# A change to a kernel

A Trainium2 kernel in raw Bass. Each change is traced through the code before it is run; then its result is given, and at the end why.

## The inputs

From the reference program:

~~~python
D_MODEL = 1024
BATCH = 1
SEQ = 256
DEPTH = 1
HEAD_DIM = 64
BLOCK_Q = 128
N_SB_HEADS = 4
DIL_PATTERNS = ((128, 1), (512, 4), (2048, 16))
N_DIL_GROUPS = len(DIL_PATTERNS)
N_DIL_HEADS = 4
N_FOX_HEADS = 4
N_DIFF_HEADS = 4
DIFF_QK_DIM = HEAD_DIM // 2
N_BRANCH = 4
BRANCH_WIDTH = 4 * HEAD_DIM
D_FF = 4 * D_MODEL
RMS_EPS = 1e-6
N_ALIBI = N_DIL_GROUPS * N_DIL_HEADS + N_DIFF_HEADS
SB_W = N_SB_HEADS * HEAD_DIM
DIL_W = N_DIL_GROUPS * N_DIL_HEADS * HEAD_DIM
FOX_W = N_FOX_HEADS * HEAD_DIM
DIFF_QK_W = N_DIFF_HEADS * 2 * DIFF_QK_DIM
DIFF_V_W = N_DIFF_HEADS * HEAD_DIM
GATE_W = N_BRANCH * D_MODEL
SPLIT_SIZES = (SB_W,) * 3 + (DIL_W,) * 3 + (FOX_W,) * 3 + (N_FOX_HEADS,) + (DIFF_QK_W, DIFF_QK_W, DIFF_V_W) + (GATE_W,)
D_IN = sum(SPLIT_SIZES)
SPLIT_OFFSETS = tuple(sum(SPLIT_SIZES[:i + 1]) for i in range(len(SPLIT_SIZES) - 1))
DEPTH_2 = 2
N_A_LAYERS = DEPTH_2 // 2
N_B_LAYERS = DEPTH_2 - N_A_LAYERS
RET_HEADS = 4
RET_CHUNK = 128
NSA_HEADS = 16
def setup_inputs(seed=0):
    out = dict(first_inputs(seed))
    for name, value in second_inputs(seed + 1).items():
        if name != "x":
            out[name + "_2"] = value
    return out
def setup_inputs(seed=0):
    import zlib
    import numpy as np
    out = dict(_drawn_inputs(seed))
    spreads = {}
    factors = {'lambda_q2': 3.128, 'lambda_k2': 2.994}
    for name, (base, spread) in spreads.items():
        noise = np.random.default_rng([zlib.crc32(name.encode()), seed]).standard_normal(out[name].shape)
        drawn = base * np.exp(spread * noise) if base else spread * noise
        out[name] = __import__('jax').numpy.asarray(drawn.astype(out[name].dtype))
    for name, factor in factors.items():
        out[name] = (out[name] * factor).astype(out[name].dtype)
    return out
~~~

## The kernel

This version passes the check below. Parts that the changes do not touch are left out, as marked.

~~~python
from contextlib import ExitStack
import numpy as np
import concourse.bass as bass
from concourse import mybir
F32 = mybir.dt.float32
F32R = mybir.dt.float32r
ALU = mybir.AluOpType
ACT = mybir.ActivationFunctionType
AX_X = mybir.AxisListType.X
P = 128
SEQ = 256
D = 1024
# ... lines 13 to 73 left out
def nsa_work_banks():
    uses, freed = {}, [("norm_lo", 28 + 2 * KT)] * 4
    n = 0
    for stage, b in NSA_STEPS:
        uses[stage, b] = []
        for j in range(3 if b in NSA_BIG else 1):
# ... lines 80 to 82 left out
            elif stage == "T":
                freed[n % 4] = ("n_pt", NSA_TURNS[b] + j + 1)
            elif stage == "PV":
                freed[n % 4] = ("y_sum", int(b[1]) + 1)
            elif stage == "turn":
# ... lines 88 to 134 left out
def build(nc, io):
    with ExitStack() as ctx:
# ... lines 137 to 367 left out
        def product_w(pe, c, g, ah, al, k0, nk, total, ready=None, at=0, last=True, toks=(0, 1), mid=None, second=False):
# ... lines 369 to 372 left out
            for t in toks:
# ... lines 374 to 389 left out
                elif k0 + nk == total:
# ... lines 391 to 414 left out
        def wide_unit(engine, name, cg, t):
# ... lines 416 to 420 left out
            elif t == 0:
# ... lines 422 to 668 left out
            post(3)
        @block.scalar
        def _(act):
            a = nc.scalar
            norm_act_squares(act, 0, lambda t: [(x_in[t], 16)])
            split_hi(act, 0)
            act.wait_ge(const_in, 16 * 2)
            norm_act_hi(act, 0, 0, 0, hh)
            for c in range(1, AHEAD):
                split_hi(act, c)
            def forget_act():
                act.wait_ge(dve_step, 2)
                a.activation(lam[:, 2:4], lam[:, 0:2], ACT.Exp).then_inc(act_step, 1)
                act.wait_ge(f_in, 1)
                a.activation(fz[:, 1], fz[:, 0], ACT.Abs).then_inc(f_e, 1)
                act.wait_ge(f_e, 1)
                a.activation(fz[:, 1], fz[:, 1], ACT.Exp, scale=-1.0).then_inc(f_e, 1)
                act.wait_ge(f_e, 2)
                a.activation(fz[:, 1], fz[:, 1], ACT.Ln, bias=1.0).then_inc(f_e, 1)
            def q_out(p):
                g = GROUP["qkv"] + 3 * p
                act.wait_ge(mm_done, 3 * p + 1)
                bank = acc[g % 2]
                if p < 5:
                    wait(act, scores_done, p - 1)
                    a.activation(q_n[:, p % 2].rearrange("p s n -> p (s n)"), bank[:], ACT.Copy,
                                 scale=-(HD ** -0.5) if p else HD ** -0.5).then_inc(acc_out[g % 2], 1)
                    return
                act.wait_ge(q_zero, 2)
                for comp in range(2):
                    for h in range(2):
                        rows = slice(HD * h + 32 * comp, HD * h + 32 * comp + 32)
                        ins = a.activation(q_n[rows, (p + comp) % 2].rearrange("p s n -> p (s n)"), bank[rows, :], ACT.Copy,
                                           scale=-(32 ** -0.5))
                ins.then_inc(acc_out[g % 2], 1)
            def v_out(p):
                g = GROUP["qkv"] + 3 * p + 2
                act.wait_ge(mm_done, 3 * p + 3)
                wait(act, pv_done, p - 3)
                a.activation(v_n[:, p % 4].rearrange("p t n -> p (t n)"), acc[g % 2][:], ACT.Copy).then_inc(acc_out[g % 2], 1)
            def sticks_log():
                t = pt_n[:].rearrange("p a n -> p (a n)")
                act.wait_ge(probs_max, 8)
                a.activation(t, s_0[:], ACT.Abs).then_inc(sb_l, 1)
                act.wait_ge(sb_l, 1)
                a.activation(t, t, ACT.Exp, scale=-1.0).then_inc(sb_l, 1)
                act.wait_ge(sb_l, 2)
                a.activation(t, t, ACT.Ln, bias=1.0).then_inc(sb_l, 1)
            def sticks_exp():
                act.wait_ge(sb_e, 1)
                a.activation(s_0[:], s_0[:], ACT.Exp).then_inc(probs_ready, 1)
            def exps(b):
                s = s_n[ATT_SLOT[b]]
                for n, (t, h) in enumerate(NSA_ROWS):
                    act.wait_ge(probs_max, 8 * b + n + 1)
                    w = P * (t + 1)
                    lo = h * P if t == 0 else 512 + h * SEQ
                    ins = a.activation(s[:, lo:lo + w], s[:, lo:lo + w], ACT.Exp, scale=-1.0,
                                       bias=negmax[:, b, 4 * t + h:4 * t + h + 1],
                                       accum_out=rowsum[:, b, 4 * t + h:4 * t + h + 1])
                ins.then_inc(probs_ready, 1)
            def pt_out(b):
                banks = att_banks("T", b)
                wait(act, pv_done, b)
                for j in range(3):
                    act.wait_ge(probs_turned, 3 * b + j + 1)
                    a.activation(pt_n[:, j, :], banks[j], ACT.Copy).then_inc(pt_ready, 1)
            def ys_hi_out(n):
                act.wait_ge(pv_done, (1, 4, 5)[n])
                a.activation(ysh1[:, 2 * n:2 * n + 2, :].rearrange("p s n -> p (s n)"), aux[:, (4, 5, 4)[n], :], ACT.Copy
                             ).then_inc(ys_hi, 1)
            for p in range(6):
                split_hi(act, 3 * p + 3)
                if p == 5:
                    pt_out(3)
                    split_hi(act, 3 * p + 4)
                    q_out(p)
                    pt_out(4)
                else:
                    q_out(p)
# ... lines 749 to 756 stand in the diff
                split_hi(act, 3 * p + 5)
                if p == 0:
                    sticks_log()
                elif p < 5:
                    exps(p)
                else:
                    ys_hi_out(1)
                if p == 3:
                    act.wait_ge(sb_c, 1)
                    a.activation(small[:, 2:5, :], small[:, 2:5, :], ACT.Exp).then_inc(act_step, 1)
                v_out(p)
                if p == 1:
                    pt_out(0)
                if p == 4:
                    pt_out(2)
            def gate_out(c):
                n = c - START["gates"]
                g = n + GROUP["gates"]
                wait(act, mm_done, c + 1)
                a.activation(gate[:, bass.ds((n * 2).value, 2), :].rearrange("p k n -> p (k n)"), acc[g.mod(2)][:],
                             ACT.Sigmoid).then_inc(acc_out[g.mod(2)], 1)
            c = START["gates"]
            ys_hi_out(2)
            split_hi(act, c + 3)
            exps(5)
            exps(6)
            split_hi(act, c + 4)
            gate_out(At(c))
            pt_out(5)
            gate_out(At(c + 1))
            split_hi(act, c + 5)
            gate_out(At(c + 2))
            pt_out(6)
            split_hi(act, c + 6)
            gate_out(At(c + 3))
            with act.Fori(0, 3) as it:
                for s in range(4):
                    cc = At(c + 4 + s, 4, it)
                    split_hi(act, cc + 3)
                    gate_out(cc)
            act.wait_ge(ys_turned, 1)
            a.activation(ysh1[:, 6:8, :].rearrange("p s n -> p (s n)"), att_banks("Y", 0)[0], ACT.Copy).then_inc(ys_hi, 1)
            split_hi(act, START["branch"] + 3)
            for j in range(4):
                if j < 3:
                    split_hi(act, START["branch"] + j + 4)
                act.wait_ge(mix_ready, j + 1)
                a.activation(hh[:, 2 * j:2 * j + 2, :], gate[:, 2 * j:2 * j + 2, :], ACT.Copy).then_inc(norm_hi, 1)
            for i in range(4):
                split_hi(act, START["out"] + i + 3)
            def norm(n, extra, slot, dst, x_waits):
                norm_act_squares(act, n, x_waits)
                hi_part(n, slot, dst)
            def hi_part(n, slot, dst):
                m = n
                for k in range(KT):
                    if k % 2 == 0:
                        act.wait_ge(turned, 4 * m + k // 2 + 1)
                    a.activation(dst[:, k, :], aux[:, k // 2, (k % 2) * SEQ:(k % 2 + 1) * SEQ], ACT.Copy,
                                 scale=gains[:, slot, k:k + 1]).then_inc(norm_hi, 1)
            def x_after(name):
                g = GROUP[name] + GROUP_COUNT[name] - 1
                return lambda t: [(acc_out[g % 2], g // 2 + 1), (acc_out[(g - 1) % 2], (g - 1) // 2 + 1)]
            norm(1, 4, 1, hh, x_after("out"))
            def hid1_hi(n, s, tile):
                wait(act, sq_ready, n + 1)
                a.activation(hid1h[:, tile, :], r1[:, s % 2, 1], ACT.Copy).then_inc(hid_hi, 1)
            for s in range(4):
                split_hi(act, START["up"] + s + 3)
                if s:
                    hid1_hi(At(s - 1), s - 1, slice(2 * s - 2, 2 * s))
            with act.Fori(0, 3) as it:
                for s in range(4):
                    split_hi(act, At(START["up"] + 4 + s + 3, 4, it))
                    n = At(3 + s, 4, it)
                    hid1_hi(n, 3 + s, bass.ds((n * 2).value, 2))
            split_hi(act, START["down"] + 3)
            hid1_hi(At(15), 15, slice(30, 32))
            def down_squares(cg, t):
                cols = slice(cg * WW, (cg + 1) * WW)
# ... lines 837 to 1031 left out
            exps_of("s3")
            turned_out("w2")
            stage_hi(13)
            exps_of("w3")
            stage_hi(14)
            turned_out("s3")
            hidden_k()
            stage_hi(15)
            exps_of("cA")
            turned_out("w3")
            hidden_v()
            turned_out("cA")
            exps_of("cB")
            turned_out("cB")
            ys_hi_of(0)
            ys_hi_of(1)
            stage_hi(16)
            ys_hi_of(2)
            ys_hi_of(3)
            stage_hi(17)
            post(2, "nsa_out", (2, 2), nsq, 1)
            norm(4, 0, 5, hh, lambda t: [(post_done, 2 * TT + t + 1)])
            ffn_act(1)
            post(3, "ffn_out_1", (6, 5), fjunk, 1)
        @block.vector
        def _(dve):
            v = nc.vector
            steps = [0]
            def chain(ins):
                steps[0] += 1
                ins.then_inc(dve_step, 1)
                dve.wait_ge(dve_step, steps[0])
            dve.wait_ge(const_in, 16 * 2)
            norm_dve_scale(dve, 0)
            split_lo(dve, 0)
            norm_dve_lo(dve, 0, 0, hl, hh)
            for c in range(1, AHEAD):
                split_lo(dve, c)
            dve.wait_ge(strip_mm, 1)
            v.tensor_scalar(stripsb[:], aux[0:16, 5, 0:384], -1.0, None, ALU.mult).then_inc(strip_out, 1)
            dve.wait_ge(table_in, 16 * 6)
            chain(v.tensor_tensor(lamp[:], lams[:, 0:4:2, :], lams[:, 1:4:2, :], ALU.mult))
            chain(v.tensor_reduce(lam[:, 0:2], lamp[:], AX_X, ALU.add))
            v.tensor_copy(wfh[:], w_f[:]).then_inc(wf_ready, 1)
            dve.wait_ge(wf_ready, 1)
            v.tensor_tensor(wfl[:], w_f[:], wfh[:].bitcast(F32), ALU.subtract).then_inc(wf_ready, 1)
            def forget_z():
                dve.wait_ge(f_done, 1)
                v.tensor_scalar(fz[:, 0], aux[0:4, 4, 0:SEQ], b_f[:, 0:1], -1.0, ALU.add, ALU.mult).then_inc(f_in, 1)
            def forget_sums():
                dve.wait_ge(f_e, 3)
                chain(v.scalar_tensor_tensor(fz[:, 0], fz[:, 0], 0.0, fz[:, 1], ALU.max, ALU.add))
                chain(v.tensor_tensor_scan(cum[:, 1], fz[:, 0], fz[:, 0], 0.0, ALU.add, ALU.max))
                v.tensor_scalar(cum[:, 0], cum[:, 1], -1.0, None, ALU.mult).then_inc(cum_out, 1)
                dve.wait_ge(act_step, 1)
                chain(v.tensor_tensor(lam[:, 4:5], lam[:, 2:3], lam[:, 3:4], ALU.subtract))
                chain(v.tensor_scalar(lam[:, 5:6], lam[:, 4:5], LAMBDA_INIT, -1.0, ALU.add, ALU.mult))
            def k_out(p):
                g = GROUP["qkv"] + 3 * p + 1
                dve.wait_ge(mm_done, 3 * p + 2)
                wait(dve, scores_done, p - 1)
                v.tensor_copy(k_n[:, p % 2].rearrange("p s n -> p (s n)"), acc[g % 2][:]).then_inc(acc_out[g % 2], 1)
            def sticks_take():
                dve.wait_ge(scores_done, 1)
                dve.wait_ge(bias_in[0], 16)
                banks, bias = att_banks("S", 0), bias_b[:, 0]
                v.tensor_tensor(s_0[:, 0:512].rearrange("p (h n) -> p h n", h=4), banks[0].rearrange("p (h n) -> p h n", h=4),
                                bias[:, :, P:SEQ], ALU.add).then_inc(probs_max, 4)
                for h in range(2):
                    rows = s_0[:, 512:1536].rearrange("p (s h n) -> p s h n", s=2, h=2)[:, :, h, :]
                    v.tensor_tensor(rows, banks[1 + h].rearrange("p (s n) -> p s n", s=2),
                                    bias.rearrange("p (s h) n -> p s h n", h=2)[:, :, h, :], ALU.add).then_inc(probs_max, 2)
            def sticks_between():
                t = pt_n[:].rearrange("p a n -> p (a n)")
                dve.wait_ge(sb_l, 3)
                chain(v.scalar_tensor_tensor(t, s_0[:], 0.0, t, ALU.max, ALU.add))
                for tt in range(TT):
                    for h in range(4):
                        w = P * (tt + 1)
                        lo = h * P if tt == 0 else 512 + h * SEQ
# ... lines 1112 to 1117 stand in the diff
                dve.wait_ge(bias_in[0], 16 * 3)
                dve.wait_ge(pv_done, 1)
                diagonal = pt_n[:].rearrange("p a n -> p (a n)")[:, 0:4 * SEQ].rearrange("p (a n) -> p a n", n=P)
                chain(v.tensor_tensor(diagonal, s_0[:, 0:4 * SEQ].rearrange("p (a n) -> p a n", n=P),
                                      ident[:].rearrange("p (a n) -> p a n", a=1).broadcast_to([P, 8, P]), ALU.mult))
                chain(v.tensor_reduce(cq[:].rearrange("p h t -> p (h t)"), diagonal, AX_X, ALU.add))
                for t in range(TT):
                    for h in range(4):
                        w = P * (t + 1)
                        lo = h * P if t == 0 else 512 + h * SEQ
                        ins = v.scalar_tensor_tensor(fox_bias[:, lo:lo + w], s_0[:, h * SEQ:h * SEQ + w], cq[:, h, t:t + 1],
                                                     bias_b[:, 0, h, SEQ - w:SEQ], ALU.subtract, ALU.add)
                ins.then_inc(fox_ready, 1)
            def scores_in(b):
                dve.wait_ge(scores_done, b + 1)
                banks, s = att_banks("S", b), s_n[ATT_SLOT[b]]
                if b == 4:
                    dve.wait_ge(fox_ready, 1)
                    dve.wait_ge(probs_turned, 3)
                else:
                    n = min(b, 5)
                    dve.wait_ge(bias_in[n % 2], 16 * (n // 2 + 1))
                    if b > 4:
                        dve.wait_ge(probs_turned, 3 * (b - 3))
                    bias = bias_b[:, n % 2]
                for t, h in NSA_ROWS:
                    w = P * (t + 1)
                    lo = h * P if t == 0 else 512 + h * SEQ
                    src = banks[0][:, h * P:(h + 1) * P] if t == 0 else banks[1 + h % 2][:, (h // 2) * SEQ:(h // 2 + 1) * SEQ]
                    add = fox_bias[:, lo:lo + w] if b == 4 else bias[:, h, SEQ - w:SEQ]
                    v.tensor_tensor_reduce(s[:, lo:lo + w], src, add, 1.0, 3.0e38, ALU.add, ALU.min,
                                           accum_out=negmax[:, b, 4 * t + h:4 * t + h + 1]).then_inc(probs_max, 1)
            def scale(b, c):
                s = s_n[ATT_SLOT[b]]
                for lo, w, cc in ((0, P, c[:, 0:4]), (512, SEQ, c[:, 4:8])):
                    p = s[:, lo:lo + 4 * w].rearrange("p (h n) -> p h n", h=4)
                    v.tensor_tensor(p, p, cc.rearrange("p (h a) -> p h a", a=1).broadcast_to([P, 4, w]), ALU.mult
                                    ).then_inc(scaled, 1)
            def ys_lo_out(n):
                dve.wait_ge(ys_hi, n + 1)
                if n == 0:
                    dve.wait_ge(cum_io, 16)
                    dve.wait_ge(strip_io, 16)
                v.tensor_tensor(ysl1[:, 2 * n:2 * n + 2, :].rearrange("p s n -> p (s n)"), aux[:, (4, 5, 4)[n], :],
                                ysh1[:, 2 * n:2 * n + 2, :].rearrange("p s n -> p (s n)").bitcast(F32), ALU.subtract
                                ).then_inc(ys_lo, 1)
            def per_row(c):
                return c.rearrange("p (t h a) -> p t h a", t=2, a=1).broadcast_to([P, 2, 4, HD])
            def og_of(i):
                return og[:, i].rearrange("p t (h d) -> p t h d", h=4)
            def diff_out(b):
                dve.wait_ge(pv_done, b + 1)
                o_bank = aux[:, ATT_Y[b], :].rearrange("p (t h d) -> p t h d", t=2, h=4)
                chain(v.reciprocal(coef[:, b, :], rowsum[:, b, :]))
                if b == 6:
                    chain(v.tensor_scalar(coef[:, 7, :], coef[:, 6, :], lam[:, 5:6], None, ALU.mult))
                v.tensor_tensor(og_of(b - 5), o_bank, per_row(coef[:, 5 if b == 5 else 7, :]), ALU.mult).then_inc(o_out, 1)
            def dilated_shift():
                m = small[:, 0, :]
                dve.wait_ge(probs_max, 32)
                chain(v.tensor_tensor(small[:, 1, :], negmax[:, 1, :], negmax[:, 2, :], ALU.min))
                chain(v.tensor_tensor(m, small[:, 1, :], negmax[:, 3, :], ALU.min))
                for i in range(3):
                    ins = v.tensor_tensor(small[:, 2 + i, :], m, negmax[:, 1 + i, :], ALU.subtract)
                ins.then_inc(sb_c, 1)
            def dilated_coef():
                dve.wait_ge(probs_ready, 4)
                dve.wait_ge(act_step, 2)
                for i in range(3):
                    ins = v.tensor_tensor(small[:, 5 + i, :], small[:, 2 + i, :], rowsum[:, 1 + i, :], ALU.mult)
                chain(ins)
                chain(v.tensor_tensor(small[:, 5, :], small[:, 5, :], small[:, 6, :], ALU.add))
                chain(v.tensor_tensor(small[:, 5, :], small[:, 5, :], small[:, 7, :], ALU.add))
                chain(v.reciprocal(small[:, 6, :], small[:, 5, :]))
                for i in range(3):
                    ins = v.tensor_tensor(coef[:, i, :], small[:, 2 + i, :], small[:, 6, :], ALU.mult)
                chain(ins)
            def forget_scale():
                dve.wait_ge(probs_ready, 5)
                chain(v.reciprocal(coef[:, 4, :], rowsum[:, 4, :]))
                scale(4, coef[:, 4, :])
            def differential():
                dve.wait_ge(o_out, 2)
                chain(v.tensor_tensor(og[:, 2], og[:, 0], og[:, 1], ALU.add))
                chain(v.tensor_tensor(og[:, 0], og[:, 2], og[:, 2], ALU.mult))
                v.tensor_reduce(small[:, 1, :], og_of(0).rearrange("p t h d -> p (t h) d"), AX_X, ALU.add).then_inc(ro_sq, 1)
                chain(v.tensor_tensor(og_of(1), og_of(2), diff_g[:].rearrange("p (a b d) -> p a b d", a=1, b=1)
                                      .broadcast_to([P, 2, 4, HD]), ALU.mult))
                dve.wait_ge(ro_r, 1)
                chain(v.tensor_scalar(small[:, 3, :], small[:, 2, :], 1.0 - LAMBDA_INIT, None, ALU.mult))
                v.tensor_tensor(ysd[:].rearrange("p t (h d) -> p t h d", h=4), og_of(1), per_row(small[:, 3, :]), ALU.mult).then_inc(ys_ready, 1)
            for p in range(6):
                split_lo(dve, 3 * p + 3)
# ... lines 1211 to 1218 stand in the diff
                if p == 3:
# ... lines 1220 to 1240 stand in the diff
                if p == 5:
                    ys_lo_out(1)
            c = START["gates"]
            ys_lo_out(2)
            split_lo(dve, c + 3)
            scores_in(6)
            split_lo(dve, c + 4)
            split_lo(dve, c + 5)
            diff_out(5)
            split_lo(dve, c + 6)
            diff_out(6)
            differential()
            with dve.Fori(0, 3) as it:
                for s in range(4):
                    split_lo(dve, At(c + 7 + s, 4, it))
            dve.wait_ge(ys_hi, 4)
            v.tensor_tensor(ysl1[:, 6:8, :].rearrange("p s n -> p (s n)"), att_banks("Y", 0)[0],
                            ysh1[:, 6:8, :].rearrange("p s n -> p (s n)").bitcast(F32), ALU.subtract).then_inc(ys_lo, 1)
            def mix_lo(j):
                dve.wait_ge(norm_hi, KT + j + 1)
                v.tensor_tensor(hl[:, 2 * j:2 * j + 2, :], gate[:, 2 * j:2 * j + 2, :],
                                hh[:, 2 * j:2 * j + 2, :].bitcast(F32), ALU.subtract).then_inc(norm_lo, 1)
            for j in range(4):
                for n in range(4):
                    if n in (1, 3):
                        split_lo_half(dve, START["branch"] + j + 3, n // 2)
                    m = 4 * j + n
                    if n < 3:
                        dve.wait_ge(branch_done, 3 * j + n + 1)
                    else:
                        dve.wait_ge(mm_done, START["branch"] + j + 1)
                    if m == 0:
                        group_out(dve, GROUP["gates"] + 14)
                        group_out(dve, GROUP["gates"] + 15)
                    gg = gate[:, n * KT + 2 * j:n * KT + 2 * j + 2, :].rearrange("p k n -> p (k n)")
                    v.tensor_tensor(gg, gg, branch_bank(m), ALU.mult).then_inc(branch_out, 1)
                    if n == 1 and j:
                        mix_lo(j - 1)
            dve.wait_ge(mix_sum, 8)
            dve.wait_ge(branch_out, 16)
            v.tensor_tensor(gate[:, 6:8, :], gate[:, 6:8, :], gate[:, 3 * KT + 6:3 * KT + 8, :], ALU.add).then_inc(mix_ready, 1)
            mix_lo(3)
            def add_to_x(name, per):
                c0, g0 = START[name], GROUP[name]
                for cg in range(2):
                    for i in range(per):
                        split_lo(dve, c0 + per * cg + i + 3)
                    for t in range(TT):
                        g = g0 + 2 * cg + t
                        wide_unit(dve, name, cg, t)
                        xs = x[:, t, cg * WW:(cg + 1) * WW]
                        v.tensor_tensor(xs, xs, acc[g % 2][:], ALU.add).then_inc(acc_out[g % 2], 1)
            def lo_part(slot, dst, hi, before):
                for k in range(KT):
                    if k % 2 == 0:
                        dve.wait_ge(norm_hi, before + k + 2)
                    v.scalar_tensor_tensor(dst[:, k, :], aux[:, k // 2, (k % 2) * SEQ:(k % 2 + 1) * SEQ],
                                           gains[:, slot, k:k + 1], hi[:, k, :].bitcast(F32),
                                           ALU.mult, ALU.subtract).then_inc(norm_lo, 1)
            add_to_x("out", 2)
            norm_dve_scale(dve, 1)
            lo_part(1, hl, hh, 12)
            with dve.Fori(0, 4) as it:
                for s in range(4):
                    c = At(START["up"] + s, 4, it)
                    n = At(s, 4, it)
                    g = At(GROUP["up"] + 2 * s, 8, it)
                    rr = r1[:, s % 2, 0]
                    split_lo_half(dve, c + 3, 0)
                    wait(dve, sub_done, n + (SPLIT["up"] + 1))
                    join(rr[:, 0], g)
                    split_lo_half(dve, c + 3, 1)
                    wait(dve, mm_done, c + 1)
                    join(rr[:, 1], g + 1)
                    group_out(dve, g)
                    group_out(dve, g + 1)
                    wait(dve, hid_lo, n + 1)
                    v.scalar_tensor_tensor(r1[:, s % 2, 1], rr, 0.0, rr, ALU.max, ALU.mult).then_inc(sq_ready, 1)
            def down_part(cg, t):
                cols = slice(cg * WW, (cg + 1) * WW)
# ... lines 1321 to 1625 left out
        def _(pe):
# ... lines 1627 to 1971 left out
            def values_of(b):
# ... lines 1973 to 1987 left out
                if kind == 0:
                    if i == 0:
                        pe.wait_ge(gate_ready, 1)
                    elif i > 1:
# ... lines 1992 to 2116 left out
def lay_out(a):
# ... lines 2118 to 2158 left out
    for name in NSA_CHUNKS:
        if name in kv_at:
            ch.append(k_tiles(kv, CW * kv_at[name]))
        elif name[0] == "q":
# ... lines 2163 to 2206 left out
~~~

## The check

Each version is built for the chip and then run in the instruction-level simulator with its race detector on. The run must end, and the outputs must be finite and agree with the reference within bounds. A version can fail by a data race, a semaphore race, a deadlock, NaN or inf, wrong values, a read of memory that it has not written, or a refusal by the build. The simulator fills memory that was never written with NaN and refuses most reads of bytes that still belong to an earlier tile. The race detector takes semaphore waits and drains, with what follows from them, as order. Queue order serves between TensorE's matmuls and transposes, except in the row-tile case below; on another engine it does not order a compute instruction's write after an earlier compute instruction's read, whatever the distance. It also counts as data races, when nothing orders them, two engines on one PSUM bank and 32-partition quadrant, reads included; two matmuls from different row tiles of one tiling mode into one bank and quadrant; and two Pool instructions in which different Q7 cores both read or both write the same 16 partitions, the cores being counted from each operand's start partition. A wait on an engine's compute instruction covers its earlier compute instructions. Most reads of SBUF or PSUM bytes last written under another tensor's name are refused, padding included.

## Change 1, to the kernel above

~~~diff
--- before.py
+++ after.py
@@ -749,8 +749,8 @@
                     split_hi(act, 3 * p + 4)
                 if p == 1:
                     sticks_exp()
+                if p == 2:
                     forget_act()
-                if p == 2:
                     ys_hi_out(0)
                 if p == 4:
                     pt_out(1)
@@ -1112,6 +1112,7 @@
                         seg = t[:, lo:lo + w][:, ::-1]
                         ins = v.tensor_tensor_scan(seg, seg, seg, 0.0, ALU.add, ALU.max)
                 chain(ins)
+                k_out(1)
                 v.tensor_tensor(s_0[:], s_0[:], t, ALU.subtract).then_inc(sb_e, 1)
             def forget_bias():
                 dve.wait_ge(cum_in, 16)
@@ -1211,8 +1212,6 @@
                 if p == 1:
                     forget_z()
                     sticks_between()
-                if p == 2:
-                    forget_sums()
                 if p == 4:
                     dilated_coef()
                     scale(1, coef[:, 0, :])
@@ -1220,21 +1219,25 @@
                     forget_bias()
                 if p == 5:
                     forget_scale()
-                if p < 2:
+                if p in (0, 3):
                     k_out(p)
                 split_lo(dve, 3 * p + 4)
+                if p == 1:
+                    scores_in(p)
                 if p == 2:
+                    forget_sums()
+                if p == 3:
                     ys_lo_out(0)
                 if p == 4:
                     scale(2, coef[:, 1, :])
-                if p > 1:
+                if p in (2, 4, 5):
                     k_out(p)
                 split_lo(dve, 3 * p + 5)
                 if p == 4:
                     scale(3, coef[:, 2, :])
                 if p == 0:
                     sticks_take()
-                else:
+                elif p > 1:
                     scores_in(p)
                 if p == 3:
                     dilated_shift()
~~~

### Trace

1. Hunks in order.
   - ScalarE: `forget_act()` moves from p == 1 (after `sticks_exp()`) to p == 2 (before `ys_hi_out(0)`). It touches `lam`, `fz`, `dve_step`, `act_step`, `f_in`, `f_e`.
   - `sticks_between`: `k_out(1)` is inserted between `chain(ins)` and the subtract that raises `sb_e`. It touches `acc`, `k_n[:, 1]`, `acc_out`, `mm_done`.
   - VectorE: `forget_sums()` at p == 2 moves from before to after `split_lo(10)`.
   - VectorE: `k_out(3)` moves ahead of `split_lo(13)`; `scores_in(1)` moves ahead of `split_lo(8)`; `ys_lo_out(0)` moves from p == 2 to p == 3 (aux bank 4, `ysl1`).

2. Is every call still made once? `k_out`: p = 0 and 3 early, 1 inside `sticks_between`, 2, 4 and 5 late, so six. `scores_in`: 1 at its new place, 2 to 5 by `elif p > 1`. `forget_sums` and `ys_lo_out(0)` run once each. `k_out` is defined before `sticks_between`, and no operand changes.

3. VectorE order now:
   - p=0: lo 3, k0, lo 4, lo 5, `sticks_take`.
   - p=1: lo 6, `forget_z`, scans, k1, subtract, lo 7, scores 1, lo 8.
   - p=2: lo 9, lo 10, `forget_sums`, k2, lo 11, scores 2.
   - p=3: lo 12, `forget_bias`, k3, lo 13, `ys_lo_out(0)`, lo 14, scores 3, shift.

4. Can `k_out(1)` stall `sb_e` for ever? It needs `mm_done` 5, that is chunk 4. Chunk 4's low split is done at p=0, and its bank is the one chunk 2 used, freed by `v_out(0)`. ScalarE issues that after `sticks_log`, which needs only `probs_max` 8. `wait(dve, scores_done, p - 1)` asks for 0. The remaining danger is TensorE turning the stick probabilities before chunk 4. That position is left out; `pt_out(0)` drains them only after `exps(1)` and `v_out(1)`, so nothing printed puts the turn that early.

5. Does `k_out(1)` disturb its surroundings? The scans end with `chain(ins)`, which waits, so `t` is complete before the subtract. `k_out` does not use `chain`, so `steps` keeps its numbers. Its `acc_out` increment is for group 4 of its bank, after group 2's by `v_out(0)` and before the later groups', whose products need that bank emptied. The increment order is kept.

6. Does `scores_in(1)` ahead of `split_lo(8)` form a cycle? It needs `scores_done` 2. Suppose TensorE computed scores 1 only after chunk 7. Chunk 7 reuses chunk 5's accumulator bank, freed by `v_out(1)`, which ScalarE issues after `exps(1)`, which waits for `probs_max` 16 from `scores_in(1)`. The passing version would then hang as well, so scores 1 precedes chunk 7 and needs split 6 at most. Split 8 is not needed.

7. `forget_act` at p=2: `dve_step` 2 and `f_in` 1 were raised earlier on VectorE. It follows `split_hi(9)`, `q_out(2)` (`mm_done` 7, `scores_done` 1) and `split_hi(10)`. Before these stand `exps(1)`, `v_out(1)` and `pt_out(0)`, which VectorE has served by the end of its p=1. VectorE reaches `dve.wait_ge(f_e, 3)` after lo 10, and ScalarE needs nothing later from VectorE to arrive there. `act_step` 1 still comes before the p == 3 increment, so the waits for 1 and 2 keep their meaning.

8. Is a later `cum_out` harmful? Its DMA queue is left out; whether weight loads stand behind that wait cannot be read. On printed lines, `forget_bias` waits `cum_in` 16 at p=3, after `forget_sums` on the same queue.

9. `ys_lo_out(0)` reads bank 4 later. Could TensorE overwrite it? The next printed tenant is the one read at `pv_done` 5, by `ys_hi_out(2)`. That product needs `pt_out(4)` at p=5; ScalarE gets there after `exps(3)`, which waits `probs_max` 32, raised by `scores_in(3)` after `ys_lo_out(0)`. A wait on an engine's compute instruction covers its earlier compute instructions, so the read is ordered. Its own waits are met: `ys_hi` 1 comes from ScalarE's p=2, and `cum_io` follows `cum_out`. `ysl1` has no printed reader before the branch products.

10. `k_out(3)` before lo 13 needs `mm_done` 11, chunk 10, with split 10 done. Chunk 10's bank waits for `v_out(2)`, after `exps(2)`, served by `scores_in(2)` at p=2. `wait(dve, scores_done, p - 1)` protects `k_n[:, 1]` from scores 1. No cycle appears.

11. Weighing: no printed line yields a race or lost increment. The riskiest new access is the late bank 4 read, closed by `probs_max` through `exps(3)`. The residual risk is a deadlock through left-out TensorE or DMA order, around `k_out(1)` or `cum_out`. The forecast is a pass.

Verdict before the run: it passes the check (chance of passing: 77 in 100).

### Result

The version passed the check. It also gave the right result on a Trainium2 chip.

## Why change 1 passed

A near version deadlocked:

~~~text
DeadlockException: Deadlock detected!
simulate(): machine quiescent with 18 timeline(s) still parked — deadlock:
  Core 0: DVE waits for PL, PL waits for DVE.
  The program has branches, so an instruction said to be still to come may never run.
  Core 0: DVE is stuck at I-2095 (EventSemaphore, just before kernel.py:1162): cum_io (Sem152) is 0 and must be >= 16. PL I-145 (DMACopy, kernel.py:526) would add 16, but PL is stuck at it.
  Core 0: PL is stuck at I-145 (DMACopy, kernel.py:526): cum_out (Sem151) is 0 and must be >= 1. DVE I-2102 (TensorScalarPtr, kernel.py:1085) would add 1, but comes 4 instructions after I-2095, where DVE is stuck.
  Core 0: ACT is stuck at I-640 (Activation
~~~

From that version to this one:

~~~diff
--- before.py
+++ after.py
@@ -1226,6 +1226,7 @@
                     scores_in(p)
                 if p == 2:
+                    forget_sums()
+                if p == 3:
                     ys_lo_out(0)
-                    forget_sums()
                 if p == 4:
                     scale(2, coef[:, 1, :])
~~~

The place where the near version broke is VectorE's order around `forget_sums()` and `ys_lo_out(0)`. `ys_lo_out(0)` executes `dve.wait_ge(cum_io, 16)`. The message shows that PL I-145, a DMACopy, would add that 16 and itself needs `cum_out` at 1. The one printed producer of `cum_out` is in `forget_sums`: `v.tensor_scalar(cum[:, 0], ...).then_inc(cum_out, 1)`.

The near version called `ys_lo_out(0)` before `forget_sums()`, both at p == 2. DVE stopped at I-2095 on `cum_io`, PL stopped at I-145 on `cum_out`, and the increment sat in I-2102, 4 instructions behind I-2095: a cycle of two engines. ACT's stop at I-640 is likely a consequence; the message is cut there.

In this version `if p == 2:` runs `forget_sums()`, and `if p == 3:` runs `ys_lo_out(0)`. The increment thus precedes the wait that depends on it. The kernel before the change had the same protection: `forget_sums()` ran before `split_lo(10)` and `ys_lo_out(0)` after it.

The deciding rule, from the message and the code, is that an engine stopped at a wait does not reach an increment later in its own stream.

The trace in hindsight. The forecast was right. Steps 3 and 9 carry it: step 3 lists `forget_sums` in p=2 and `ys_lo_out(0)` in p=3, and step 9 says "cum_io follows cum_out". The two are never joined into the cycle that the swapped order makes, and step 11 calls the bank 4 read the riskiest new access and names a deadlock around `cum_out` only as a residual risk.

"needs only `probs_max` 8" holds apart from `sticks_log`'s own `sb_l` increments. Step 9 calls its waits met without naming `strip_io` 16, whose producer is left out.

Steps 4, 6, 7, 8 and 9 rest partly on left-out TensorE, split or DMA code. The pass settles that `k_out(1)` and the later `cum_out` make no deadlock in the simulator; the chip run separately gave the right result.

To carry over. When calls are moved within one engine's stream, follow each wait through the other engine's DMA to the increment it depends on, and check that this increment stands earlier in the same stream, as `cum_out` in `forget_sums` must before `cum_io` in `ys_lo_out(0)`.
